# A change to a kernel

A Trainium2 kernel in raw Bass. Each change is traced through the code before it is run; then its result is given, and at the end why.

## The inputs

From the reference program:

~~~python
D_MODEL = 1024
BATCH = 1
SEQ = 512
DEPTH = 2
HEAD_DIM = 64
RET_HEADS = 8
DIL_HEADS = 8
SB_HEADS = D_MODEL // HEAD_DIM
RET_WIDTH = RET_HEADS * HEAD_DIM
DIL_WIDTH = DIL_HEADS * HEAD_DIM
SB_WIDTH = SB_HEADS * HEAD_DIM
HYB_IN = 4 * RET_WIDTH + 3 * DIL_WIDTH
D_FF = 2816
BLOCK = 128
RET_CHUNK = 128
RET_ROPE_THETA = 10000.0
ROPE_THETA = 500000.0
ROPE_DIM = HEAD_DIM // 4
DILATED_PATTERNS = ((128, 1), (512, 4), (2048, 16))
NORM_EPS = 1e-6
GN_EPS = 1e-5
N_EVEN = (DEPTH + 1) // 2
N_ODD = DEPTH // 2
MIX_WIDTH = D_MODEL
POOL_WIDTH = D_MODEL // 2
POOL_WINDOWS = (2, 4, 8, 16)
POOL_GROUPS = len(POOL_WINDOWS)
POOL_GC = POOL_WIDTH // POOL_GROUPS
NSA_HEADS = (MIX_WIDTH - POOL_WIDTH) // HEAD_DIM
KV_GROUPS = 2
HEADS_PER_GROUP = NSA_HEADS // KV_GROUPS
N_BRANCH = 3
CMP_LEN = 32
CMP_STRIDE = 16
SEL_LEN = 64
SEL_TOPN = 16
WINDOW = 512
Q_BLOCK = 128
D_FF_2 = 4 * D_MODEL
ROPE_THETA_2 = 10000.0
EPS = 1e-6
NEG = -1e30
FORCED_SCORE = 1e4
def setup_inputs(seed=0):
    out = dict(first_inputs(seed))
    for name, value in second_inputs(seed + 1).items():
        if name != "x":
            out[name + "_2"] = value
    return out
def setup_inputs(seed=0):
    import zlib
    import numpy as np
    out = dict(_drawn_inputs(seed))
    spreads = {}
    factors = {'ffn1_norm': 3.903,
     'ffn2_norm': 5.185,
     'ret_gn': 6.666,
     'final_norm': 2.67,
     'b_mod_2': 2.736,
     'norm1_2': 6.794,
     'q_norm_2': 8.0,
     'k_norm_2': 8.0}
    for name, (base, spread) in spreads.items():
        noise = np.random.default_rng([zlib.crc32(name.encode()), seed]).standard_normal(out[name].shape)
        drawn = base * np.exp(spread * noise) if base else spread * noise
        out[name] = __import__('jax').numpy.asarray(drawn.astype(out[name].dtype))
    for name, factor in factors.items():
        out[name] = (out[name] * factor).astype(out[name].dtype)
    return out
~~~

## The kernel

This version passes the check below. Parts that the changes do not touch are left out, as marked.

~~~python
from contextlib import ExitStack
import numpy as np
import concourse.bass as bass
from concourse import mybir
P = 128
SEQ = 512
D = 1024
KC = D // P
TB = SEQ // P
HD = 64
DEPTH = 2
D_FF = 2816
# ... lines 13 to 17 left out
N_CMP, CMP_LEN, CMP_STRIDE = 31, 32, 16
POOL_WINDOWS = (2, 4, 8, 16)
NEG = -1e30
# ... lines 21 to 26 left out
RADD = bass.bass_isa.ReduceOp.add
CONST_COLS = {}
PARAM_COLS = {}
def layout(table, items):
    at = 0
    for name, width in items:
        table[name] = (at, width)
        at += width
# ... lines 35 to 41 stand in the diff
NORMS = ["ffn1_0", "mix_0", "ffn2_0", "ffn1_1", "mix_1", "ffn2_1", "final", "n1_0", "n2_0", "n1_1", "n2_1"]
N_PARAM = layout(PARAM_COLS, [
    ("norms", len(NORMS) * KC), ("ret_gn", 4), ("c", KC), ("b_mod", DEPTH * 48), ("pool_scale", DEPTH * 4),
    ("q_norm", DEPTH), ("k_norm", DEPTH * 3), ("pe", DEPTH * 2 * CMP_LEN),
])
# ... lines 47 to 85 left out
def hybrid_stack_kernel(nc, A, out, stop=None):
# ... lines 87 to 96 left out
    for l in range(L):
        ffn(3 * l, wslice("ffn1_w_in", l), wslice("ffn1_w_out", l))
        phases.append(("norm", 3 * l + 1, None))
        if l % 2 == 0:
# ... lines 101 to 103 left out
            of = ("rot", "cos", "sin")
# ... lines 105 to 168 left out
    with ExitStack() as ctx:
        place = [16512]
        def sb(name, shape, dt=F32, at=None):
            words = int(np.prod(shape[1:]))
            offset = place[0] if at is None else at
            t = nc.alloc_sbuf_tensor_at(name, shape, dt, offset=offset)
            if at is None:
# ... lines 176 to 179 left out
        xT = sb("xT", [P, KC, SEQ])
# ... lines 181 to 183 left out
        h_hi = sb("h_hi", [P, KC, SEQ], F32R)
        h_lo = sb("h_lo", [P, KC, SEQ], F32R)
        act = sb("act", [P, FF_CHUNKS, SEQ])
        scr_at = place[0]
        a_hi = sb("a_hi", [P, 2, 2 * SEQ], F32R)
        a_lo = sb("a_lo", [P, 2, 2 * SEQ], F32R)
        stage_at = place[0]
        stage = sb("stage", [P, 2, 2 * SEQ])
        nbuf = sb("nbuf", [P, 2, SEQ])
        rstd = sb("rstd", [P, SEQ])
# ... lines 194 to 200 left out
        gates = sb("gates", [P, TB, 24])
        small = sb("small", [P, 64])
        rcol = sb("rcol", [P, TB])
        scr = sb("scr", [P, 12, SEQ], F32, at=scr_at)
# ... lines 205 to 213 left out
        p_cmp = nbuf[:, :, :].rearrange("p a t -> p (a t)").rearrange("p (i h n) -> p i h n", i=TB, h=8)
        assert place[0] <= 229368, place[0]
        ps = ctx.enter_context(nc.psum_tensor("ps", [P, 8, SEQ], F32))
        mod_rows = nc.dram_tensor("mod_rows", (DEPTH * 6, D), F32, kind="Internal").ap()
        def C(name, lo=0, n=None):
            at, width = CONST_COLS[name]
            return consts[:, at + lo:at + (width if n is None else lo + n)]
        def PR(name, i, n=1):
            at, _ = PARAM_COLS[name]
            return params[:, at + i:at + i + n]
        s = {}
        for name in [
            "in_loaded", "bank_done", "bcast_done", "gate_normed", "norm_chain", "w_hi_done", "w_lo_done", "slab_used", "evac_act", "evac_dve", "relu_done",
            "a_hi_done", "a_lo_done", "up_normed", "x_ready", "sq_done", "ssq_done", "ssq_read", "rms_done", "rstd_done",
            "h_full", "h_hi_done", "h_lo_done", "rope_cos", "rope_rot", "rope_sin", "rope_done",
            "hn_sq", "hn_sum", "hn_ms", "hn_rms", "hn_chain", "hn_bcast", "hn_done",
            "dec_loaded", "ret_s", "ret_p", "ret_o", "ret_copy", "ret_mean", "ret_cen", "ret_sq", "ret_var",
# ... lines 231 to 237 stand in the diff
            "cb_o", "mod_silu", "mod_loaded", "mod_mul", "mod_add", "mod_red", "mod_row", "mod_col", "mod_bias",
            "gmod_one", "gmod_done", "stored", "dve_chain", "act_chain", "mix_done_act", "mix_done_dve", "v_bd",
        ]:
            s[name] = sem(name)
# ... lines 242 to 269 left out
        def proj_piece_T(pe, e, bank, piece, inc, ks=range(KC), before=None, after=None):
            wbuf, hbuf = (w_hi, w_lo), (h_hi, h_lo)
            for i, k in enumerate(ks):
                if before:
                    before(i)
                for n, (a, b) in enumerate(THREE):
                    at = k * 256 + piece * P
                    mm = pe.matmul(ps[:, bank], wbuf[a][:, e % 2, at:at + P], hbuf[b][:, k],
# ... lines 278 to 280 left out
            if inc:
                mm.then_inc(s["slab_used"], 1)
        def pe_stats(pe, c, i):
            n = c.norm - 1
            pe.wait_ge(s["sq_done"], KC * n + i + 1)
            for b in range(TB):
                mm = pe.matmul(ps[:, 0, b:b + 1], nbuf[:, i % 2, b * P:(b + 1) * P], C("col_d"),
                               start=(i == 0 and b == 0), stop=(i == KC - 1 and b == TB - 1), skip_group_check=True)
            mm.then_inc(s["ssq_done"], 1)
        def pe_bcast(pe, c):
            pe.wait_ge(s["norm_chain"], 6 * c.norm)
            for b in range(TB):
                mm = pe.matmul(ps[:, 1, b * P:(b + 1) * P], rcol[:, b:b + 1].to_broadcast([P, P]), C("ident"),
                               start=True, stop=True)
            mm.then_inc(s["bcast_done"], 1)
# ... lines 296 to 307 left out
        def pe_proj(pe, c, n, kind):
# ... lines 309 to 314 left out
            def step(j, e):
# ... lines 316 to 326 left out
                for t in range(TB):
                    o = ps[:, bank + t // 2, (t % 2) * 256:(t % 2) * 256 + width]
                    for k in range(KC):
                        for m, (a, b) in enumerate(THREE):
                            mm = pe.matmul(o, hbuf[b][:, k, t * P:(t + 1) * P],
                                           wbuf[a][:, (s0 + e) % 2, k * 256:k * 256 + width],
                                           start=(k == 0 and m == 0), stop=(k == KC - 1 and m == 2))
                mm.then_inc(s["slab_used"], 1)
# ... lines 335 to 342 left out
        def pe_outp(pe, c, n):
            s0, r0 = c.slab, c.outp
            wbuf, abuf = (w_hi, w_lo), (a_hi, a_lo)
            def products(e, half, d, first, final):
                for m, (a, b) in enumerate(THREE):
                    at = half * D + d * P
                    mm = pe.matmul(ps[:, d], wbuf[a][:, (s0 + e) % 2, at:at + P],
# ... lines 350 to 368 left out
            for d in range(KC):
                mm = products(0, 1, d, False, False)
            mm.then_inc(s["slab_used"], 1)
            def step(j, e):
                begin(j)
                for half in range(2):
                    for d in range(KC):
                        mm = products(e, half, d, False, False)
                mm.then_inc(s["slab_used"], 1)
            first_then_pairs(pe, 1, n - 1, step)
            begin(n - 1)
            for d in update_order(c):
                products(n - 1, 0, d, False, False)
                mm = products(n - 1, 1, d, False, True)
                mm.then_inc(s["slab_used" if d == update_order(c)[-1] else "bank_done"], 1)
# ... lines 384 to 387 left out
        def beside_proj(eng, c, n, last, step_work, split, a_split=None):
# ... lines 389 to 400 left out
        def a_split_hi(eng, c, j, e, ahead=0):
# ... lines 402 to 407 left out
        def a_split_lo(eng, c, j, e, ahead=0):
# ... lines 409 to 433 left out
        def pe_rope(pe, c, xs, rot):
            for i, (x, o) in enumerate(xs):
# ... lines 436 to 438 left out
                pe.matmul(o, C(rot), x, start=True, stop=True).then_inc(s["rope_rot"], 1)
            c.rope += len(xs)
        def dve_rope(eng, c, xs, cos, sin, tmp):
            for i, (x, o) in enumerate(xs):
                n, width = c.rope + i, x.shape[-1]
                xc, xs_ = tmp[:, n % 2, 0:width], tmp[:, 2 + n % 2, 0:width]
                eng.tensor_tensor(xc, x, C(cos, 0, width), ALU.mult).then_inc(s["rope_cos"], 1)
                eng.wait_ge(s["rope_rot"], n + 1)
                eng.tensor_tensor(xs_, o, C(sin, 0, width), ALU.mult).then_inc(s["rope_sin"], 1)
                eng.wait_ge(s["rope_cos"], n + 1)
                eng.wait_ge(s["rope_sin"], n + 1)
                eng.tensor_tensor(x, xc, xs_, ALU.add).then_inc(s["rope_done"], 1)
# ... lines 451 to 453 left out
        def pe_hn_sum(pe, c, sqs, col):
            c.hnsq += len(sqs)
            pe.wait_ge(s["hn_sq"], c.hnsq)
            for j, x in enumerate(sqs):
                for b, m in hn_width(x):
                    at = col + 8 * j + 2 * b
                    mm = pe.matmul(ps[0:m, 3, at:at + 2], x[:, b * P:b * P + m], C("head_cols"), start=True, stop=True)
            mm.then_inc(s["hn_sum"], 1)
# ... lines 462 to 465 left out
        def dve_hn_factor(eng, c, m, w, col, upto=None, eps=EPS):
# ... lines 467 to 477 left out
        def pe_hn_bcast(pe, c, x, o, r, j):
            for b, m in hn_width(x):
                at = 8 * j + 2 * b
                mm = pe.matmul(o[:, b * P:b * P + m], r[0:m, at:at + 2].rearrange("p h d -> p (h d)"),
                               C("ident")[0:m, 0:m], start=True, stop=True)
            mm.then_inc(s["hn_bcast"], 1)
# ... lines 484 to 489 left out
        def qk_rows(h):
            return slice((h % 2) * HD, (h % 2) * HD + HD)
# ... lines 492 to 497 left out
        def pe_attention(pe, c, spec):
# ... lines 499 to 505 left out
            for i in range(n + 9):
# ... lines 507 to 514 left out
                if 2 <= i <= n + 1:
                    g, h = jobs[i - 2]
                    I = spec["groups"][g][0]
# ... lines 518 to 525 left out
                if 3 <= i <= n + 2:
# ... lines 527 to 532 left out
                    for b in range(I + 1):
                        mm = pe.matmul(ps[:, 4 + ag % 2, h * HD:(h + 1) * HD], scr[:, 4 + a % 2, b * P:(b + 1) * P],
                                       spec["v"](br, h, b), start=(b == 0), stop=(b == I))
                    mm.then_inc(s["att_o"], 1)
# ... lines 537 to 549 left out
        def act_attention(eng, c, spec):
# ... lines 551 to 554 left out
            for i in range(n + 9):
                if i < n:
                    g, h = jobs[i]
                    W = (spec["groups"][g][0] + 1) * P
# ... lines 559 to 564 left out
                    eng.activation(p_buf(spec, a)[:, 0:W], s_buf(a)[:, 0:W], ACT.Exp, bias=small[:, 4 + a % 4:5 + a % 4],
                                   scale=HD ** -0.5, accum_out=small[:, 8 + 8 * (ag % 2) + h:9 + 8 * (ag % 2) + h]
                                   ).then_inc(s["att_exp"], 1)
                if 2 <= i <= n + 1:
                    g, h = jobs[i - 2]
                    W = (spec["groups"][g][0] + 1) * P
# ... lines 571 to 574 left out
                    eng.copy(scr[:, 4 + a % 2, 0:W], ps[:, 2 + a % 2, 0:W]).then_inc(s["att_pt"], 1)
                if i in y_at:
                    I = y_at[i]
# ... lines 578 to 584 left out
        def dve_attention(eng, c, spec):
            jobs = att_jobs(spec)
            n = len(jobs)
            for i in range(n + 4):
                if i < n:
                    g, h = jobs[i]
                    I = spec["groups"][g][0]
                    W = (I + 1) * P
# ... lines 593 to 627 left out
        def link(eng, ins, also=None):
# ... lines 629 to 635 left out
        def _(sp):
# ... lines 637 to 650 left out
            for pi, ph in enumerate(phases):
                if ph[0] == "proj":
                    kind, w, off = ph[2][0]
                    def fill(dst, j):
                        d3 = dst.rearrange("p (k n) -> p k n", n=256)
                        if kind == "pair":
# ... lines 657 to 682 left out
                elif ph[0] == "rope" and not decays_asked:
                    decays_asked = True
                    sp.wait_ge(s["x_ready"], KC * sum(q[0] == "outp" for q in phases[:pi]))
                    sp.dma_start(scr[:, 0:8], A["decays"].rearrange("h p t -> p h t")).then_inc(s["dec_loaded"], 16)
                elif ph[0] == "nsa_pre" and ph[2] == 0:
# ... lines 688 to 690 left out
                    for g in range(2):
                        rows_g = slice(g * HD, g * HD + HD)
                        sp.dma_start(scr[rows_g, 4:12].rearrange("p a t -> p (a t)").rearrange("p (b l o) -> p b l o", b=2, l=CMP_LEN),
# ... lines 694 to 700 left out
        Q0, K0 = 8, 12
        ret_v = act[:, 4:8]
        head_v = act[:, 16:20]
        nsa_v = act[:, 20:22].rearrange("p a t -> p (a t)").rearrange("p (b n) -> p b n", b=TB)
        dil_spec = {
            "groups": [(I, 0, True, True) for I in range(TB)], "q": Q0, "y": 4, "mask": "mask_dil", "gate": None,
            "spare": act[:, 20],
            "k": lambda br, h: act[qk_rows(h), K0 + h // 2],
            "v": lambda br, h, b: head_v[:, b, h * HD:(h + 1) * HD],
        }
        def nsa_k(br, h):
            straight = h % 2 == h // 4
            return act[qk_rows(h), (17 + br) if straight else (16 + 3 * br)]
        nsa_spec = {
            "groups": [(I, br, False, br == 1) for I in range(TB) for br in range(2)], "q": 12, "y": 4,
# ... lines 716 to 718 left out
            "v": lambda br, h, b: nsa_v[:, b, br * P + (h // 4) * HD:br * P + (h // 4) * HD + HD],
        }
        def rope_xs(c, chunks):
            return [(act[:, ch], ps[:, (c.rope + i) % 2]) for i, ch in enumerate(chunks)]
# ... lines 723 to 728 stand in the diff
                "p (l n) -> p l n", n=N_CMP)
        def evac_projection(ph, i, bank, mine):
            src = ps[:, bank + mine]
            if ph[0] == "projT":
# ... lines 733 to 742 left out
        def beside_projection(eng, c, ph, last, split, mine, name):
            for i in range(len(ph[2])):
# ... lines 745 to 750 left out
                elif ph[0] == "projT" and mine == 1:
                    eng.wait_ge(s["rstd_done"], c.norm)
                    for piece in range(2):
                        dst, src = evac_projection(ph, i, bank, piece)
                        scale = ph[4] if ph[4] is not None and i < 2 else 1.0
                        ins = eng.scalar_tensor_tensor(dst, src, scale, rstd[:, :], ALU.mult, ALU.mult)
                    ins.then_inc(s[name], 1)
                elif ph[0] == "projV" and mine == 0:
                    eng.wait_ge(s["rstd_done"], c.norm)
                    for b in range(TB):
# ... lines 761 to 773 left out
        def _(pe):
            c = Cursor()
            pe.wait_ge(s["in_loaded"], 48)
            for ph in phases:
# ... lines 778 to 802 left out
                elif ph[0] == "retention":
                    wait_projections(pe, c)
                    pe.wait_ge(s["rope_done"], c.rope)
                    for i in range(33):
                        if i < 32:
                            h, J = i // 4, i % 4
                            if i >= 2:
                                pe.wait_ge(s["ret_p"], i - 1)
                            pe.matmul(ps[:, 2 + i % 2, 0:SEQ - J * P], act[qk_rows(h), K0 + h // 2, J * P:(J + 1) * P],
                                      act[qk_rows(h), Q0 + h // 2, J * P:], start=True, stop=True
                                      ).then_inc(s["ret_s"], 1)
                        if i:
                            h, J = (i - 1) // 4, (i - 1) % 4
                            pe.wait_ge(s["ret_p"], i)
                            if J == 0 and h % 2 == 0 and h >= 4:
                                pe.wait_ge(s["ret_copy"], h // 2 - 1)
                            pe.matmul(ps[qk_rows(h), (h // 2) % 2, J * P:], ret_v[:, J, h * HD:(h + 1) * HD],
                                      scr[:, 8 + (i - 1) % 2, 0:SEQ - J * P], start=(J == 0), stop=(J == 3)
                                      ).then_inc(s["ret_o"], 1)
                elif ph[0] == "group_norm":
                    step = ph[1]
                    if step == 0:
                        pe.wait_ge(s["ret_copy"], 4)
                        for g in (0, 1):
                            pe.matmul(ps[:, g], C("bones"), act[:, g], start=True, stop=True).then_inc(s["ret_mean"], 1)
                    elif step == 1:
                        pe_hn_sum(pe, c, [nbuf[:, 0], nbuf[:, 1]], 0)
                        pe.wait_ge(s["ret_cen"], 2)
                        for g in (2, 3):
                            pe.matmul(ps[:, g - 2], C("bones"), act[:, g], start=True, stop=True).then_inc(s["ret_mean"], 1)
                    elif step == 2:
# ... lines 834 to 837 left out
                        pe_hn_sum(pe, c, [nbuf[:, 0], nbuf[:, 1]], 0)
# ... lines 839 to 846 left out
                    pe_attention(pe, c, dil_spec)
                    pe.wait_ge(s["yt_y"], c.yt)
                elif ph[0] == "stick":
                    wait_projections(pe, c)
# ... lines 851 to 877 stand in the diff
                        for J in range(TB):
                            mm = pe.matmul(ps[qk_rows(h), 4 + pair % 2, J * P:], head_v[:, J, h * HD:(h + 1) * HD],
                                           scr[:, 8 + J, 0:SEQ - J * P], start=(J == 0), stop=(J == 3))
                        mm.then_inc(s["sb_o"], 1)
                    for J in (3, 2, 1, 0):
                        sb_z(0, J)
                    for h in range(8):
                        if h:
                            sb_o(h - 1)
                        for J in (3, 2, 1, 0):
                            if h < 7:
                                sb_z(h + 1, J)
                            sb_a(h, J)
                    sb_o(7)
                    c.sb += 32
                    c.sbh += 8
                    pe.wait_ge(s["sb_y"], c.sbh // 2)
                elif ph[0] == "nsa":
                    l = ph[1]
                    wait_projections(pe, c)
# ... lines 898 to 900 left out
                    for I in range(TB):
                        for h in range(8):
                            straight = h % 2 == h // 4
                            at = I * P + (h // 2) * 32
                            mm = pe.matmul(ps[:, h % 2, at:at + N_CMP], act[qk_rows(h), 12 + h // 2, I * P:(I + 1) * P],
                                           k_cmp[qk_rows(h), 0 if straight else 1, 0:N_CMP], start=True, stop=True)
                    mm.then_inc(s["cb_s"], 1)
                    for I in range(TB):
                        if I % 2 == 0:
                            pe.wait_ge(s["cb_exp"], 2 * l + I // 2 + 1)
                        for g in range(2):
                            at = (I % 2) * 256 + g * P
                            tr = pe.transpose(ps[:, 2 + I // 2, at:at + P],
                                              p_cmp[:, I, 4 * g:4 * g + 4].rearrange("p h n -> p (h n)"), C("ident"))
                        if I % 2:
                            tr.then_inc(s["cb_t"], 1)
                    for I in range(TB):
                        if I % 2 == 0:
                            pe.wait_ge(s["cb_pt"], 2 * l + I // 2 + 1)
                        for g in range(2):
                            at = (I % 2) * 256 + g * P
                            mm = pe.matmul(ps[:, 4 + I, g * 256:(g + 1) * 256], scr[:, 4 + I // 2, at:at + P],
                                           v_cmp[:, g], start=True, stop=True)
                        mm.then_inc(s["cb_mix"], 1)
                    pe.wait_ge(s["cb_o"], TB * (l + 1))
# ... lines 926 to 933 left out
                elif ph[0] == "nsa_pre":
                    l, step = ph[1:]
                    if step == 1:
                        pe_hn_sum(pe, c, [nbuf[:, 0], nbuf[:, 1]], 0)
                        pe.wait_ge(s["cm_w"], 80 * (l + 1))
                        pe.wait_ge(s["cm_kp"], 2 * (l + 1))
                        w1 = scr[:, 4:12].rearrange("p a t -> p (a t)").rearrange("p (b l o) -> p b l o", b=2, l=CMP_LEN)
                        for kv in range(2):
                            for g in range(2):
                                r = slice(g * HD, g * HD + HD)
                                for j in range(CMP_LEN):
                                    mm = pe.matmul(ps[r, 2, 32 * kv:32 * kv + N_CMP], w1[r, kv, j], windows(kv)[r, j],
                                                   start=(j == 0), stop=(j == CMP_LEN - 1))
                            mm.then_inc(s["cm_h"], 1)
                    elif step == 2:
# ... lines 949 to 952 left out
                        for g in range(2):
                            r = slice(g * HD, g * HD + HD)
                            pe.matmul(ps[r, 2, 64:64 + N_CMP], w2[r, 0], hid[r, 0, 0:N_CMP], start=True, stop=True)
                            mm = pe.matmul(cmp_values(g), hid[r, 1, 0:N_CMP], w2[r, 1], start=True, stop=True)
                        mm.then_inc(s["cm_o"], 1)
                    elif step == 3:
                        pe.wait_ge(s["v_bd"], 8 * (l + 1))
                        pe_hn_sum(pe, c, [nbuf[:, 0], nbuf[:, 1]], 0)
# ... lines 961 to 981 left out
        def _(eng):
# ... lines 983 to 988 left out
            for pi, ph in enumerate(phases):
                last = pi == last_slabs
                if ph[0] == "norm":
                    n = c.norm
                    c.deferred = ph[2] is None
                    for i, k in enumerate(c.order):
# ... lines 995 to 1002 left out
                        eng.activation(nbuf[:, i % 2], xT[:, k], ACT.Square).then_inc(s["sq_done"], 1)
# ... lines 1004 to 1010 left out
                    if ph[2] not in (None, "final"):
                        for i, k in enumerate(c.order):
                            eng.wait_ge(s["h_full"], KC * (c.hnorms - 6) + i + 1)
                            at = ph[2][0] * 48 + ph[2][1] * KC + k
                            eng.activation(h_hi[:, k], nbuf[:, i % 2], ACT.Identity, bias=mods[:, at:at + 1]
# ... lines 1016 to 1021 left out
                elif ph[0] == "proj":
                    def work(j, e, bank, split):
# ... lines 1024 to 1027 left out
                        if ph[1] == "swiglu":
                            eng.wait_ge(s["gate_normed"], j + (c.proj - c.relus + 1))
                            eng.activation(stage[:, q % 2, 0:SEQ], stage[:, q % 2, 0:SEQ], ACT.Silu
# ... lines 1031 to 1051 left out
                elif ph[0] == "group_norm":
# ... lines 1053 to 1057 left out
                    if step in (0, 1):
                        if step == 1:
                            eng.wait_ge(s["hn_sum"], 1)
                        for i in range(2):
                            g = 2 * step + i
                            eng.wait_ge(s["ret_cen"], g + 1)
                            eng.activation(nbuf[:, i], act[:, g], ACT.Square).then_inc(s["hn_sq"], 1)
                    if step == 3:
                        eng.wait_ge(s["ret_y"], 4)
                elif ph[0] == "dilated":
                    wait_projections(eng, c)
                    act_attention(eng, c, dil_spec)
                    eng.wait_ge(s["yt_y"], c.yt)
                elif ph[0] == "stick":
                    wait_projections(eng, c)
                    b0, h0 = c.sb, c.sbh
                    eng.preload_act_table_set("natural_log_exp_and_others")
                    def sb_softplus(i):
                        b, W = b0 + i, SEQ - (3 - i % 4) * P
                        u = nbuf[:, b % 2, 0:W]
# ... lines 1078 to 1084 stand in the diff
                        eng.activation(u, u, ACT.Ln, bias=1.0).then_inc(s["sb_ln"], 1)
                    def sb_weights(i):
                        b, J = b0 + i, 3 - i % 4
# ... lines 1088 to 1094 stand in the diff
                            sb_softplus(i)
                        if i >= 4:
                            sb_weights(i - 4)
                    c.sb += 32
                    c.sbh += 8
                    eng.wait_ge(s["sb_y"], c.sbh // 2)
                elif ph[0] == "nsa":
                    l = ph[1]
                    wait_projections(eng, c)
                    for half in range(2):
                        eng.wait_ge(s["cb_sub"], 2 * l + half + 1)
                        p = p_cmp[:, 2 * half:2 * half + 2, :, 0:N_CMP]
                        eng.activation(p, p, ACT.Exp, scale=HD ** -0.5).then_inc(s["cb_exp"], 1)
                    for half in range(2):
                        eng.wait_ge(s["cb_t"], 2 * l + half + 1)
                        eng.copy(scr[:, 4 + half], ps[:, 2 + half]).then_inc(s["cb_pt"], 1)
                    eng.wait_ge(s["cb_o"], TB * (l + 1))
# ... lines 1112 to 1117 left out
                elif ph[0] == "nsa_pre":
                    l, step = ph[1:]
                    def squares(chunk):
                        eng.wait_ge(s["evac_act"], c.proj)
                        eng.wait_ge(s["evac_dve"], c.proj)
                        for i in range(2):
                            eng.activation(nbuf[:, i], act[:, chunk + i], ACT.Square).then_inc(s["hn_sq"], 1)
# ... lines 1125 to 1158 left out
        def _(eng):
# ... lines 1160 to 1162 left out
            for g in range(DEPTH * 6):
# ... lines 1164 to 1169 left out
                for k in range(KC):
# ... lines 1171 to 1175 left out
                    else:
# ... lines 1177 to 1179 left out
                        eng.tensor_tensor(m_acc[:, :], m_acc[:, :], m_in[:, k % 2], ALU.add).then_inc(s["mod_add"], 1)
# ... lines 1181 to 1189 left out
                if part == 5:
# ... lines 1191 to 1195 left out
                    for half in range(2):
                        scale = mods[:, l * 48 + (3 * half + 1) * KC:l * 48 + (3 * half + 2) * KC]
                        eng.tensor_scalar(gmod[:, l, half], scale, 1.0, None, ALU.add).then_inc(s["gmod_one"], 1)
# ... lines 1199 to 1204 left out
            for pi, ph in enumerate(phases):
# ... lines 1206 to 1211 left out
                for g, win in enumerate(POOL_WINDOWS):
                    u = act[:, 8 + g]
                    cur, span = u, 1
                    for a in range(g + 1):
                        nxt = sums[a % 2]
                        eng.tensor_copy(nxt[:, 0:span], cur[:, 0:span]).then_inc(s["pl_sum"], 1)
# ... lines 1218 to 1231 left out
        def _(eng):
# ... lines 1233 to 1236 left out
            for pi, ph in enumerate(phases):
                last = pi == last_slabs
                if ph[0] == "norm":
# ... lines 1240 to 1276 left out
                    elif not c.deferred:
# ... lines 1278 to 1287 left out
                        def low(i):
                            k = c.order[i]
                            at = l * 48 + part * KC + k
# ... lines 1291 to 1301 left out
                elif ph[0] == "proj":
                    def work(j, e, bank, split):
                        q = c.proj + e
                        st = stage[:, q % 2]
                        if ph[1] == "swiglu":
                            eng.wait_ge(s["slab_used"], j + (c.slab + 1))
                            eng.tensor_tensor(st[:, 0:SEQ], ps[:, bank], rstd[:, :], ALU.mult).then_inc(s["gate_normed"], 1)
                            eng.tensor_tensor(st[:, SEQ:], ps[:, bank + 1], rstd[:, :], ALU.mult).then_inc(s["up_normed"], 1)
# ... lines 1310 to 1314 left out
                            eng.tensor_tensor(dst, st[:, 0:SEQ], st[:, SEQ:], ALU.mult).then_inc(s["evac_dve"], 1)
# ... lines 1316 to 1329 left out
                elif ph[0] == "outp":
# ... lines 1331 to 1335 left out
                    def update(i, ph=ph, order=c.order, base=base, slabs=c.slab):
# ... lines 1337 to 1339 left out
                        else:
                            at = ph[4][1] * 48 + ph[4][2] * KC + d
                            g = mods[:, at:at + 1]
# ... lines 1343 to 1346 left out
                        eng.scalar_tensor_tensor(xT[:, d], ps[:, d], g, xT[:, d], ALU.mult, ALU.add
# ... lines 1348 to 1362 left out
                elif ph[0] == "retention":
# ... lines 1364 to 1368 left out
                    for i in range(32):
                        h, J = i // 4, i % 4
                        W = SEQ - J * P
# ... lines 1372 to 1374 left out
                        eng.tensor_tensor(scr[:, 8 + i % 2, 0:W], ps[:, 2 + i % 2, 0:W], scr[:, h, 0:W], ALU.mult
# ... lines 1376 to 1380 left out
                elif ph[0] == "group_norm":
# ... lines 1382 to 1385 left out
                    def scale(g, bank):
# ... lines 1387 to 1398 left out
                    elif step == 2:
                        scale(0, 0)
                        scale(1, 1)
                        dve_hn_factor(eng, c, P, 16, 0, eps=GN_EPS)
                    elif step == 3:
                        scale(2, 2)
                        scale(3, 3)
                        eng.wait_ge(s["ret_y"], 4)
                elif ph[0] == "dilated":
                    wait_projections(eng, c)
                    dve_attention(eng, c, dil_spec)
# ... lines 1410 to 1415 stand in the diff
                        eng.wait_ge(s["sb_ln"], b + 1)
# ... lines 1417 to 1430 stand in the diff
                    c.sb += 32
                    c.sbh += 8
                elif ph[0] == "nsa":
                    l = ph[1]
                    wait_projections(eng, c)
                    mx, den = cm_s[:, 0], cm_s[:, 1]
                    def blocks(v):
                        return v.rearrange("p (i h) -> p i h", i=TB)
                    eng.wait_ge(s["cb_s"], l + 1)
                    mask = C("mask_cmp").rearrange("p (i n) -> p i n", i=TB)[:, :, 0:N_CMP].unsqueeze(2)
                    for odd in range(2):
                        link(eng, eng.tensor_tensor(
                            p_cmp[:, :, :, 0:N_CMP].rearrange("p i (a b) n -> p i a b n", b=2)[:, :, :, odd],
                            ps[:, odd].rearrange("p (i a n) -> p i a n", i=TB, a=4)[:, :, :, 0:N_CMP],
                            mask.to_broadcast([P, TB, 4, N_CMP]), ALU.add), "cb_sm")
# ... lines 1446 to 1453 left out
                    link(eng, eng.tensor_reduce(blocks(den), pc, AX, ALU.add))
# ... lines 1455 to 1458 left out
                    for I in range(TB):
                        eng.wait_ge(s["cb_mix"], TB * l + I + 1)
                        link(eng, eng.tensor_tensor(scr[:, 6 + I].rearrange("p (h d) -> p h d", h=8),
# ... lines 1462 to 1465 left out
                elif ph[0] == "nsa_pre":
                    l, step = ph[1:]
                    tmp = scr[:, 4:8]
                    if step == 0:
                        wait_projections(eng, c)
                        for kv in range(2):
                            src = act[:, 16 + 3 * kv].rearrange("p (n j) -> p j n", j=CMP_STRIDE)
                            for a in range(2):
                                pe_ = PR("pe", (2 * l + kv) * CMP_LEN + a * CMP_STRIDE, CMP_STRIDE)
                                ins = eng.tensor_tensor(windows(kv)[:, a * CMP_STRIDE:(a + 1) * CMP_STRIDE],
                                                        src[:, :, a:a + N_CMP],
                                                        pe_.unsqueeze(2).to_broadcast([P, CMP_STRIDE, N_CMP]), ALU.add)
# ... lines 1478 to 1489 left out
                    elif step == 3:
# ... lines 1491 to 1493 left out
                        dve_rope(eng, c, [(act[:, 17 + i], ps[:, i]) for i in range(2)], "cos", "sin", tmp)
# ... lines 1495 to 1499 left out
                    elif step == 5:
                        eng.wait_ge(s["hn_done"], c.hn)
                        dve_rope(eng, c, [(act[:, 12 + i], ps[:, i]) for i in range(2)], "cos", "sin", tmp)
                        for i in range(2):
                            dve_hn_scale(eng, c, act[:, 14 + i], ps[:, 2 + i], PR("q_norm", l))
                    elif step == 6:
                        eng.wait_ge(s["hn_done"], c.hn)
                        dve_rope(eng, c, [(act[:, 14 + i], ps[:, i]) for i in range(2)], "cos", "sin", tmp)
                        dve_rope(eng, c, [(k_compressed, ps[:, 2, 0:N_CMP])], "cos_cmp", "sin_cmp", tmp)
                        link(eng, eng.memset(p_cmp[:, :, :, N_CMP:], 0.0))
def constants():
    t = np.zeros((P, N_CONST), np.float32)
    def put(name, value):
        at, width = CONST_COLS[name]
        t[:, at:at + width] = value
    p = np.arange(P)
    put("ones", 1.0)
    put("col_d", 1.0 / D)
    put("bones", (p[:, None] // HD == p[None, :] // HD) / HD)
    put("ident", np.eye(P))
# ... lines 1520 to 1524 left out
            elif i % HD < 2 * half:
                r[i - half, i] = 1.0
        return r
    put("rot", rotation(HD // 2))
# ... lines 1529 to 1535 stand in the diff
        inv = (f32(1.0) / (f32(theta) ** (np.arange(half, dtype=f32) / f32(half)))).astype(f32)
        return (pos.astype(f32)[:, None] * inv[None, :]).astype(f32).astype(np.float64)
    def by_partition(fn, half, theta, pos, rest):
        a = fn(angles(half, theta, pos)).T
# ... lines 1540 to 1544 left out
    pos = np.arange(SEQ)
    put("cos", by_partition(np.cos, 32, 10000.0, pos, 1.0))
    put("sin", by_partition(np.sin, 32, 10000.0, pos, 0.0))
    put("cos_dil", by_partition(np.cos, 8, 500000.0, pos, 1.0))
    put("sin_dil", by_partition(np.sin, 8, 500000.0, pos, 0.0))
    dist = p[:, None] + (SEQ - P) - np.arange(SEQ)[None, :]
    put("mask_causal", np.where(dist >= 0, 0.0, NEG))
    count = ((dist <= 128).astype(int) + (dist % 4 == 0) + (dist % 16 == 0)) * (dist >= 0)
    put("mask_dil", np.where(count > 0, 8.0 * np.log(np.maximum(count, 1)), NEG))
    end = np.minimum(np.arange(32), N_CMP - 1) * CMP_STRIDE + CMP_LEN - 1
    put("cos_cmp", by_partition(np.cos, 32, 10000.0, end, 1.0))
    put("sin_cmp", by_partition(np.sin, 32, 10000.0, end, 0.0))
    seen = (np.arange(32)[None, None, :] * CMP_STRIDE + CMP_LEN - 1 <= p[:, None, None] + P * np.arange(TB)[None, :, None])
    seen &= np.arange(32)[None, None, :] < N_CMP
    put("mask_cmp", np.where(seen, 0.0, NEG).reshape(P, TB * 32))
    head = 1.0 / np.minimum(np.arange(16)[None, :] + 1, np.array(POOL_WINDOWS)[:, None])
    put("pool_head", np.broadcast_to(head.reshape(1, 64), (P, 64)))
    put("head_cols", (p[:, None] // HD == np.arange(2)[None, :]) / HD)
    return t
def decays():
    h = np.arange(8, dtype=np.float32)
    log_g = np.log((1.0 - 2.0 ** (-5.0 - h)).astype(np.float32)).astype(np.float64)
    dist = np.arange(SEQ)[None, None, :] - np.arange(P)[None, :, None]
    t = np.where(dist >= 0, np.exp(np.maximum(dist, 0) * log_g[:, None, None]), 0.0) * HD ** -0.5
    return np.ascontiguousarray(t.astype(np.float32))
def lay_out(inputs):
    a = {n: np.ascontiguousarray(inputs[n]) for n in WEIGHTS}
    a["xT"] = np.ascontiguousarray(inputs["x"].reshape(SEQ, KC, P).transpose(2, 1, 0))
# ... lines 1573 to 1597 left out
def kernel(**inputs):
# ... lines 1599 to 1602 left out
    A = {n: nc.dram_tensor(f"in_{n}", a.shape, mybir.dt.from_np(a.dtype), kind="ExternalInput").ap()
         for n, a in arrays.items()}
    out = nc.dram_tensor("out_T", (P, KC, SEQ), F32, kind="ExternalOutput").ap()
    hybrid_stack_kernel(nc, A, out)
    r = run_bass_kernel_spmd(nc, [{f"in_{n}": a for n, a in arrays.items()}], core_ids=[0])
    return np.ascontiguousarray(r.results[0]["out_T"].transpose(2, 1, 0)).reshape(1, SEQ, D)
~~~

## The check

Each version is built for the chip and then run in the instruction-level simulator with its race detector on. The run must end, and the outputs must be finite and agree with the reference within bounds. A version can fail by a data race, a semaphore race, a deadlock, NaN or inf, wrong values, a read of memory that it has not written, or a refusal by the build. The simulator fills memory that was never written with NaN and refuses most reads of bytes that still belong to an earlier tile.

## Change 1, to the kernel above

~~~diff
--- before.py
+++ after.py
@@ -35,7 +35,7 @@
     return at
 N_CONST = layout(CONST_COLS, [
     ("ones", P), ("bones", P), ("ident", P), ("rot", P), ("rot_dil", P), ("neg_tri", P), ("neg_one", P),
-    ("neg_diag", P), ("strict", P), ("cos", SEQ), ("sin", SEQ), ("cos_dil", SEQ), ("sin_dil", SEQ),
+    ("strict", P), ("cos", SEQ), ("sin", SEQ), ("cos_dil", SEQ), ("sin_dil", SEQ),
     ("mask_causal", SEQ), ("mask_dil", SEQ), ("cos_cmp", 32), ("sin_cmp", 32), ("mask_cmp", TB * 32),
     ("pool_head", 4 * 16), ("col_d", 1), ("head_cols", 2),
 ])
@@ -231,7 +231,7 @@
             "ret_gate", "ret_y",
             "att_s", "att_max", "att_neg", "att_exp", "att_t", "att_pt", "att_o", "att_rec", "att_w", "att_y",
             "att_add", "yt_t", "yt_y",
-            "sb_z", "sb_abs", "sb_e", "sb_ln", "sb_sp", "sb_msk", "sb_a", "sb_exp", "sb_o", "sb_y",
+            "sb_z", "sb_abs", "sb_e", "sb_ln", "sb_sp", "sb_msk", "sb_head", "sb_sum", "sb_cut", "sb_a", "sb_exp", "sb_o", "sb_y",
             "pl_sum", "pl_tail", "pl_x", "pl_mm", "pl_y", "gate_sig",
             "cm_w", "cm_kp", "cm_h", "cm_act", "cm_o", "cm_k", "cm_v", "cm_zero", "cm_vz", "kd_copy",
             "cb_s", "cb_sm", "cb_mx", "cb_mc", "cb_sub", "cb_exp", "cb_den", "cb_dc", "cb_rec", "cb_t", "cb_pt", "cb_mix",
@@ -723,6 +723,10 @@
         def cmp_values(g):
             return ps[0:N_CMP, 2, 128:128 + HD] if g == 0 else ps[0:N_CMP, 3, 64:64 + HD]
         rope_tmp = scr[:, 8:12]
+        def sb_bank(b):
+            return ps[:, (0, 1, 2, 3, 6, 7)[b % 6]]
+        def sb_tail(J):
+            return act[:, 20 + J, 0:SEQ - (J + 1) * P] if J < 2 else None
         k_compressed = k_cmp[:, 0, 0:N_CMP]
         def windows(kv):
             return scr[:, 2 * kv:2 * kv + 2].rearrange("p a t -> p (a t)")[:, 0:CMP_LEN * N_CMP].rearrange(
@@ -851,27 +855,26 @@
                     b0, h0 = c.sb, c.sbh
                     def sb_z(h, J):
                         b = b0 + 4 * h + 3 - J
-                        if b >= 2:
-                            pe.wait_ge(s["sb_sp"], b - 1)
-                        pe.matmul(ps[:, b % 2, 0:SEQ - J * P], act[qk_rows(h), K0 + h // 2, J * P:(J + 1) * P],
+                        if b >= 6:
+                            pe.wait_ge(s["sb_exp"], b - 5)
+                        pe.matmul(sb_bank(b)[:, 0:SEQ - J * P], act[qk_rows(h), K0 + h // 2, J * P:(J + 1) * P],
                                   act[qk_rows(h), Q0 + h // 2, J * P:], start=True, stop=True).then_inc(s["sb_z"], 1)
                     def sb_a(h, J):
                         b = b0 + 4 * h + 3 - J
                         W = SEQ - J * P
                         pe.wait_ge(s["sb_msk"], b + 1)
-                        if b >= 2:
-                            pe.wait_ge(s["sb_exp"], b - 1)
-                        o = ps[:, 2 + b % 2]
+                        o = sb_bank(b)
                         sp_of = lambda j: scr[:, 4 * ((h0 + h) % 2) + j, 0:SEQ - j * P]
-                        pe.matmul(o[:, 0:W], act[qk_rows(h), K0 + h // 2, J * P:(J + 1) * P],
-                                  act[qk_rows(h), Q0 + h // 2, J * P:], start=True, stop=False)
-                        pe.matmul(o[:, 0:W], C("neg_tri"), sp_of(J), start=False, stop=False)
-                        for j in range(J + 1, TB):
-                            pe.matmul(o[:, (j - J) * P:W], C("neg_one"), sp_of(j), start=False, stop=False)
-                        pe.matmul(o[:, 0:P], C("ident"), C("neg_diag"), start=False, stop=True
-                                  ).then_inc(s["sb_a"], 1)
+                        mm = pe.matmul(o[:, 0:W], C("neg_tri"), sp_of(J), start=False, stop=(J == 3),
+                                       skip_group_check=True)
+                        if J < 3:
+                            if J < 2:
+                                pe.wait_ge(s["sb_sum"], 2 * (h0 + h) + 2 - J)
+                            mm = pe.matmul(o[:, P:W], C("neg_one"), sp_of(3) if J == 2 else sb_tail(J),
+                                           start=False, stop=True, skip_group_check=True)
+                        mm.then_inc(s["sb_a"], 1)
                     def sb_o(h):
-                        pe.wait_ge(s["sb_exp"], b0 + 4 * h + 4)
+                        pe.wait_ge(s["sb_cut"], b0 + 4 * h + 4)
                         pair = (h0 + h) // 2
                         if h % 2 == 0 and pair >= 2:
                             pe.wait_ge(s["sb_y"], pair - 1)
@@ -1078,7 +1081,7 @@
                         eng.wait_ge(s["sb_z"], b + 1)
                         if b >= 2:
                             eng.wait_ge(s["sb_sp"], b - 1)
-                        eng.activation(u, ps[:, b % 2, 0:W], ACT.Abs).then_inc(s["sb_abs"], 1)
+                        eng.activation(u, sb_bank(b)[:, 0:W], ACT.Abs).then_inc(s["sb_abs"], 1)
                         eng.wait_ge(s["sb_abs"], b + 1)
                         eng.activation(u, u, ACT.Exp, scale=-1.0).then_inc(s["sb_e"], 1)
                         eng.wait_ge(s["sb_e"], b + 1)
@@ -1088,7 +1091,7 @@
                         eng.wait_ge(s["sb_a"], b + 1)
                         if h0 + i // 4 >= 1:
                             eng.wait_ge(s["sb_o"], h0 + i // 4)
-                        eng.activation(scr[:, 8 + J, 0:SEQ - J * P], ps[:, 2 + b % 2, 0:SEQ - J * P], ACT.Exp
+                        eng.activation(scr[:, 8 + J, 0:SEQ - J * P], sb_bank(b)[:, 0:SEQ - J * P], ACT.Exp
                                        ).then_inc(s["sb_exp"], 1)
                     for i in range(36):
                         if i < 32:
@@ -1410,6 +1413,22 @@
                 elif ph[0] == "stick":
                     wait_projections(eng, c)
                     b0, h0 = c.sb, c.sbh
+                    def sb_cut(i):
+                        b, J = b0 + i, 3 - i % 4
+                        eng.wait_ge(s["sb_exp"], b + 1)
+                        w = scr[:, 8 + J, 0:P]
+                        eng.tensor_tensor(w, w, C("strict"), ALU.min).then_inc(s["sb_cut"], 1)
+                    def sb_sums(h):
+                        if h0 + h:
+                            eng.wait_ge(s["sb_a"], 4 * (h0 + h))
+                        sp_of = lambda j: scr[:, 4 * ((h0 + h) % 2) + j, 0:SEQ - j * P]
+                        for J in (1, 0):
+                            o, nxt = sb_tail(J), sp_of(J + 1)
+                            later = sp_of(3) if J == 1 else sb_tail(1)
+                            eng.tensor_copy(o[:, 0:P], nxt[:, 0:P]).then_inc(s["sb_head"], 1)
+                            eng.wait_ge(s["sb_head"], 2 * (h0 + h) + 2 - J)
+                            eng.tensor_tensor(o[:, P:], nxt[:, P:], later, ALU.add).then_inc(s["sb_sum"], 1)
+                            eng.wait_ge(s["sb_sum"], 2 * (h0 + h) + 2 - J)
                     for i in range(32):
                         b, h, J = b0 + i, i // 4, 3 - i % 4
                         W = SEQ - J * P
@@ -1417,14 +1436,21 @@
                         if h0 + h >= 2:
                             eng.wait_ge(s["sb_a"], 4 * (h0 + h - 1))
                         o = scr[:, 4 * ((h0 + h) % 2) + J, 0:W]
-                        eng.scalar_tensor_tensor(o, ps[:, b % 2, 0:W], 0.0, nbuf[:, b % 2, 0:W], ALU.max, ALU.add
+                        eng.scalar_tensor_tensor(o, sb_bank(b)[:, 0:W], 0.0, nbuf[:, b % 2, 0:W], ALU.max, ALU.add
                                                  ).then_inc(s["sb_sp"], 1)
                         eng.wait_ge(s["sb_sp"], b + 1)
                         eng.tensor_tensor(o[:, 0:P], o[:, 0:P], C("strict"), ALU.mult).then_inc(s["sb_msk"], 1)
+                        eng.wait_ge(s["sb_msk"], b + 1)
+                        if J == 1:
+                            sb_sums(h)
+                        if i >= 5:
+                            sb_cut(i - 5)
                         if h % 2 == 0 and h and J == 0:
                             pair = (h0 + h) // 2 - 1
                             eng.wait_ge(s["sb_o"], 2 * pair + 2)
                             eng.tensor_copy(act[:, pair], ps[:, 4 + pair % 2]).then_inc(s["sb_y"], 1)
+                    for i in range(27, 32):
+                        sb_cut(i)
                     pair = (h0 + 7) // 2
                     eng.wait_ge(s["sb_o"], 2 * pair + 2)
                     eng.tensor_copy(act[:, pair], ps[:, 4 + pair % 2]).then_inc(s["sb_y"], 1)
@@ -1529,7 +1555,6 @@
     put("rot_dil", rotation(HD // 8))
     put("neg_tri", -(p[:, None] >= p[None, :]).astype(np.float32))
     put("neg_one", -1.0)
-    put("neg_diag", np.where(p[:, None] < p[None, :], 0.0, NEG))
     put("strict", (p[:, None] < p[None, :]))
     def angles(half, theta, pos):
         f32 = np.float32
~~~

### Trace

1. The hunks in order.
- CONST_COLS loses `neg_diag` (P columns).
- The semaphore list gains `sb_head`, `sb_sum`, `sb_cut`.
- New helpers: `sb_bank(b)` picks PSUM bank (0,1,2,3,6,7)[b % 6]. `sb_tail(J)` is `act[:, 20 + J]`, 384 wide for J=0 and 256 for J=1.
- PE: `sb_z` writes `sb_bank(b)` behind `sb_exp`. `sb_a` accumulates into the same bank and waits on `sb_sum`. `sb_o` now waits on `sb_cut`.
- ACT: the Abs read and the Exp read move to `sb_bank(b)`.
- DVE: new `sb_cut` (min with `strict` on `scr[:, 8+J, 0:P]`) and `sb_sums` (the tails). The sp read moves to `sb_bank(b)`, and a tail loop runs cuts 27..31.
- `constants()` drops `put("neg_diag", ...)`.

2. Constants. `neg_diag` leaves the layout, the `put` and its one printed use in `sb_a` together. `sb_cut` uses `strict`, which is still put. The space used shrinks by 512 bytes per partition. This closes.

3. Names and shapes of the tails. For J=1, nxt is sp_of(2), 256 wide. `o[:, 0:P]` copies its first 128 columns, and `o[:, P:]` (128) adds sp_of(3) (128). For J=0, nxt is sp_of(1), 384 wide, and later is `sb_tail(1)`, 256 wide, matching `o[:, P:]`. So tail(0) holds sp(1), sp(2), sp(3) aligned as the old loop `o[:, (j - J) * P:W]` placed them. For J=2, sp_of(3) is 128 wide against `o[:, P:W]` with W=256. The algebra is kept. `act` has chunks 20 and 21, since `nsa_v = act[:, 20:22]` slices them; `head_v` stops at chunk 19 and K at 15. No stick operand overlaps them.

4. Are all tail inputs written at the call? DVE walks J = 3,2,1,0, and `sb_sums(h)` runs at J == 1 after `eng.wait_ge(s["sb_msk"], b + 1)`. By then sp(3), sp(2), sp(1) are written and masked. Counts for h=0: J=1 waits `sb_head` 1 and `sb_sum` 1, and J=0 waits 2 and 2. PE `sb_a` waits 2h+1 for J=1 and 2h+2 for J=0, which matches. The add for J=0 reads tail(1) after `sb_sum` 1. This closes.

5. PSUM reuse. b=0..5 take banks 0,1,2,3,6,7, and b=6 returns to bank 0 behind `sb_exp` >= 1, the last reader of block 0. Within a bank the order is z, then ACT Abs (`sb_z`), then DVE sp (`sb_ln`), then PE `sb_a` (`sb_msk`), then ACT Exp (`sb_a`). Each pair of engines is separated by a wait on a completion. Output pairs use banks 4 and 5, disjoint from the six.

6. Accumulation. `sb_z` writes with start=True. The Trainium skill's PSUM page says a matmul without `first_mm` adds where the bit is set, and other engines' accesses leave the bits alone. The z columns 0:W are all set, and `neg_tri` then `neg_one` add over 0:W and P:W. No other group opens in that bank before Exp. The values hold: z minus the sums.

7. The cut. `min(w, strict)` gives 0 where strict is 0, as w is an exponential, and w where strict is 1 if w <= 1. There w is exp(z - softplus(z) - more), at most 1 up to rounding. Values agree with the old mask as long as Exp stays finite. The printed lines do not bound z, so overflow stays a side question.

8. The lags. ACT: for i in range(36), softplus(i) if i < 32, then `sb_weights(i - 4)` if i >= 4. DVE: at i, wait `sb_ln` i+1, sp, msk, possible sums, then `sb_cut(i - 5)` if i >= 5. So weights(3) follows softplus(7) on ACT, but cut(3) comes at DVE i=8. Does PE demand cut(3) before it feeds i=8?

9. PE by hand with b0=0, h0=0.
- Start: `sb_z(0, J)` gives b=0..3, so `sb_z` reaches 4.
- h=0: z b=4, a(0,3), z b=5, a(0,2), z b=6 (needs `sb_exp` 1), a(0,1), z b=7 (needs `sb_exp` 2), a(0,0). `sb_z` reaches 8 and `sb_a` 4.
- h=1: `if h: sb_o(h - 1)` comes first, so `sb_o(0)` runs `pe.wait_ge(s["sb_cut"], b0 + 4 * h + 4)`, that is `sb_cut` >= 4. Only after it does the J loop call `sb_z(2, 3)`, which is b=8.

10. Does h=0 get through? z b=6 needs weights(0), at ACT i=4 after softplus(4). That softplus needs `sb_z` 5 (issued) and `sb_sp` 3. weights(0) needs `sb_a` 1, and a(0,3) needs only `sb_msk` 1. z b=7 needs weights(1) after softplus(5), which needs `sb_z` 6 and `sb_sp` 4; z b=5 was issued before z b=6. DVE i=2 runs `sb_sums(0)` with no `sb_a` wait. At i=5 DVE waits `sb_exp` 1 for cut(0), which arrives. At i=6 `sb_sums(1)` waits `sb_a` 4: a(0,0) follows z b=7, whose `sb_exp` 2 needs nothing past DVE i=3, so it arrives. cut(1) follows at i=6 and cut(2) at i=7. ACT i=7 does softplus(7) and weights(3), so `sb_exp` reaches 4. `sb_cut` stands at 3.

11. Who supplies the fourth cut? Only `sb_cut(3)`, at DVE i=8. Ahead of it in that trip stands `eng.wait_ge(s["sb_ln"], b + 1)`, `sb_ln` >= 9. The ninth Ln is softplus(8) on ACT, which first runs `eng.wait_ge(s["sb_z"], b + 1)`, `sb_z` >= 9. The ninth `sb_z` is z b=8, which PE issues after `sb_o(0)`. PE waits on `sb_cut` 4, DVE on `sb_ln` 9, ACT on `sb_z` 9. The cycle closes. The trailing `for i in range(27, 32)` loop comes after trip 31 and cannot help.

12. Does the old form show the same cycle? There `sb_o(0)` waited `sb_exp` >= 4, met by weights(3) at ACT i=7, whose softplus(7) needs only `sb_z` 8. The extra trip of lag in the cut is what passes the boundary. A nonzero b0 shifts every count alike, and all three waits carry the same offset.

13. Remaining places. Overwriting `scr[:, 8 + J]` for a later head waits on `sb_o`, so the cut and the value product are ordered. `sb_tail` rewrites wait `sb_a` 4(h0+h), after every reader of the previous head. DVE reads and writes the same `w` slice in `sb_cut`, after Exp completes. No race appears in blocks 0..7.

14. Weighing. Tails, banks, accumulation and masks all close; overflow in Exp is only possible. The three-engine cycle of step 11 is met on every schedule, in the first stick phase, at its second head. The forecast is a deadlock, with PE at `sb_o(0)`, ACT at softplus(8) and DVE at trip 8.

Verdict before the run: it deadlocks (chance of passing: 2 in 100).

### Result

The version deadlocked.

~~~text
DeadlockException: Deadlock detected!
simulate(): machine quiescent with 40 timeline(s) still parked — deadlock:
  Core 0: DVE waits for ACT, ACT waits for PE, PE waits for DVE.
  The program has branches, so an instruction said to be still to come may never run.
  Core 0: DVE is stuck at I-17116 (EventSemaphore, just before kernel.py:1439): sb_ln (Sem161) is 8 and must be >= 9. ACT I-12600 (Activation, kernel.py:1088) would add 1, but
~~~

## Trying a fix

Step 11 found it: DVE's `sb_ln` 8, needing 9, is trip 8; the message is cut at "but". The fourth cut must precede that wait. Merely moving `sb_cut(i - 5)` to the trip's top would strand trip 11: its `sb_o` wait needs `sb_cut(7)`. Lag four serves both.

~~~diff
--- before.py
+++ after.py
@@ -1444,11 +1444,11 @@
                         if J == 1:
                             sb_sums(h)
-                        if i >= 5:
-                            sb_cut(i - 5)
+                        if i >= 4:
+                            sb_cut(i - 4)
                         if h % 2 == 0 and h and J == 0:
                             pair = (h0 + h) // 2 - 1
                             eng.wait_ge(s["sb_o"], 2 * pair + 2)
                             eng.tensor_copy(act[:, pair], ps[:, 4 + pair % 2]).then_inc(s["sb_y"], 1)
-                    for i in range(27, 32):
+                    for i in range(28, 32):
                         sb_cut(i)
                     pair = (h0 + 7) // 2
~~~

Trip 7 now supplies the fourth cut. It waits for `sb_weights(3)`, which follows softplus(7) and needs only masks and sums already issued. Trip 11 supplies the eighth before its `sb_o` wait, and trips 19 and 27 repeat this. The tail's four cuts keep the total at 32. The remaining risk is a value or accumulation fault hidden by the deadlock, such as `sb_a` adding to a closed group; that seems modest. Chance of passing: 88 in 100.

The patched version passed the check.

The patched version passed, so the deadlock is gone and the feared fault in `sb_a` did not show; it was not run on a chip. The patch cures the fault and keeps the change whole, giving up one trip of slack between Exp and cut. "must precede that wait" is too strong: issuing z b=8 before `sb_o(0)` also breaks this ring, though at lag five trip 11 would still be stranded, as its `sb_o` wait needs `sb_cut(7)` of trip 12. "only masks and sums" omits that `sb_a(0, 0)` follows z b=7, which waits for `sb_exp` 2.

## Why change 1 failed

The deciding rule comes from the code and the message: each of the three waits precedes, in its engine's program, what would satisfy another. PE issues z blocks one head, that is four blocks, ahead. The weights followed with a lag of four, so `sb_o` asked only for work within blocks already issued; a lag of five crossed that boundary. A chip would hang too.

The trace in hindsight. The forecast was right, by the right cause. Step 11 decided it, and steps 9 and 10, on which it rests, recount correctly. Step 12's "needs only `sb_z` 8" is too strong: softplus(7) also waits for `sb_sp` 6, which is met without z b=8, so its conclusion holds. Step 7 left Exp overflow open; the failing run does not settle it, while the patched version keeps the same `ALU.min` cut and met the check with finite outputs. The PE and ACT instructions stuck are likely the `sb_cut` and `sb_z` waits, by the count.

To carry over. When a new stage on another engine is placed between a producer and its consumer with a trip lag, count the trip in which the last unit the consumer needs is made, and check that no wait ahead of it on that engine, in that trip or an earlier one, needs, directly or through other engines, work that the consumer's engine issues only after its own wait.
